# A change to a kernel

A Trainium2 kernel in Tile. Each change is traced through the code before it is run; then its result is given, and at the end why.

## The inputs

From the reference program:

~~~python
D_MODEL = 1024
BATCH = 1
SEQ = 256
DEPTH = 2
PLE_DIM = 256
N_HEADS = 16
HEAD_DIM = 64
ATT_DIM = N_HEADS * HEAD_DIM
NSA_KV_HEADS = 4
NSA_KV_DIM = NSA_KV_HEADS * HEAD_DIM
CMP_BLOCK = 32
CMP_STRIDE = 16
CMP_HIDDEN = 256
SEL_BLOCK = 64
SEL_TOPN = 16
WINDOW = 512
NSA_Q_BLOCK = 64
NSA_PROJ = ATT_DIM + 6 * NSA_KV_DIM + 3 * N_HEADS
MOBA_KV_HEADS = 4
MOBA_KV_DIM = MOBA_KV_HEADS * HEAD_DIM
MOBA_BLOCK = 256
MOBA_TOPK = 3
MOBA_Q_BLOCK = 16
N_GROUPS = 4
EXPERTS_PER_GROUP = 8
N_EXPERTS = N_GROUPS * EXPERTS_PER_GROUP
TOPK_IN_GROUP = 2
D_EXPERT = 128
NORM_EPS = 1e-6
FORCED_SCORE = 1e9
DEPTH_2 = 1
D_MIX = D_MODEL
D_POOL = D_MIX // 2
D_ATTN = D_MIX - D_POOL
POOL_WINDOWS = (2, 4, 8, 16)
N_POOL_GROUPS = len(POOL_WINDOWS)
POOL_GROUP_DIM = D_POOL // N_POOL_GROUPS
N_HEADS_2 = D_ATTN // HEAD_DIM
DILATION_PAIRS = ((128, 1), (512, 4), (2048, 16))
Q_BLOCK = 128
D_PROJ_IN = D_POOL + 3 * D_ATTN
D_FF = 2816
N_MOD = 9
EPS = 1e-6
_drawn_inputs = setup_inputs
def setup_inputs(seed=0):
    out = dict(first_inputs(seed))
    for name, value in second_inputs(seed + 1).items():
        if name != "x":
            out[name + "_2"] = value
    return out
def setup_inputs(seed=0):
    import zlib
    import numpy as np
    out = dict(_drawn_inputs(seed))
    spreads = {}
    factors = {'ln_ple': 2.721,
     'a_ck_pos': 4.009,
     'k_norm_shared': 3.111,
     'b_q_norm': 2.934,
     'moe_b_expert': 3.181,
     'b_ada_2': 4.014,
     'g_ffn1_2': 8.0,
     'g_mix_2': 6.733,
     'pool_scale_2': 8.0,
     'g_ffn2_2': 8.0}
    for name, (base, spread) in spreads.items():
        noise = np.random.default_rng([zlib.crc32(name.encode()), seed]).standard_normal(out[name].shape)
        drawn = base * np.exp(spread * noise) if base else spread * noise
        out[name] = jnp.asarray(drawn.astype(out[name].dtype))
    for name, factor in factors.items():
        out[name] = (out[name] * factor).astype(out[name].dtype)
    return out
~~~

## The kernel

This version passes the check below. Parts that the changes do not touch are left out, as marked.

~~~python
from contextlib import ExitStack, nullcontext
import numpy as np
import concourse.bass as bass
import concourse.tile as tile
from concourse import mybir
F32 = mybir.dt.float32
F32R = mybir.dt.float32r
BF16 = mybir.dt.bfloat16
I32 = mybir.dt.int32
AF = mybir.ActivationFunctionType
OP = mybir.AluOpType
AX = mybir.AxisListType
P = 128
T = 256
D = 1024
KT = 8
EPS = 1e-6
BIG = 1e30
CAP = 32
K = dict(
    raw=9,
    e=7,
    w4=5,
    load_at=[1, 1],
    over_at=1,
    defer=0,
    kinds='rwwrererrrrwrr',
    mid='e',
    recycle=0,
    aside=4,
    aside_ple=1,
    norm_a=1,
# ... lines 33 to 39 stand in the diff
    sw='svvv',
    hp={'rstd': 30, 'silu': 200, 'qn': 100, 'finish': 300, 'split': 60, 'gain': 200},
    keep=[0, 0],
    xlo='g',
    wlo='v',
    head={'nsa': 0, 'ple': 1, 'moba': 0, 'mixer': 1},
    split_first=1,
    w1_early=1,
# ... lines 48 to 52 left out
class Packed:
    def __init__(self):
        self.at, self.n, self.parts = {}, 0, []
    def add(self, name, a):
        a = np.ascontiguousarray(a, dtype=np.float32).reshape(P, -1)
        self.at[name] = (self.n, a.shape[1])
        self.n += a.shape[1]
        self.parts.append(a)
    def array(self):
        return np.ascontiguousarray(np.concatenate(self.parts, axis=1))
def shape_constants():
# ... lines 64 to 66 left out
    c.add("ident", np.eye(P))
    c.add("first_gain", np.zeros((P, KT)))
# ... lines 69 to 76 left out
    c.add("iota", np.tile(np.arange(256)[None], (P, 1)))
    slopes = (2.0 ** (-8.0 * np.arange(1, 17) / 16)).astype(np.float32)
    c.add("slope", np.tile(slopes[None], (P, 1)))
    half = (np.arange(P) // 64)[:, None]
    inv = (np.float64(0.125) / slopes).astype(np.float32)
    c.add("qsc", inv[2 * np.arange(8)[None] + half])
    slopes2 = (2.0 ** (-np.arange(1.0, 9.0))).astype(np.float32)
    inv2 = (0.125 / slopes2).astype(np.float32)
    c.add("qsc2", inv2[2 * np.arange(4)[None] + half])
    mult = ((dist <= 128).astype(np.float32) + (dist % 4 == 0) + (dist % 16 == 0)) * (dist >= 0)
# ... lines 87 to 115 left out
def lay_out(inp):
    a = {k: np.asarray(v) for k, v in inp.items()}
    c, m, _, _ = shape_constants()
# ... lines 119 to 140 left out
    bias = np.concatenate([a["moe_b_group"], np.full((2, 4), -BIG, np.float32), a["moe_b_expert"]], axis=1)
# ... lines 142 to 171 left out
class Block:
    def __init__(self, ctx, tc, A, out, c_at, m_at, s_at, dbg=None):
        self.tc, self.nc, self.A, self.out = tc, tc.nc, A, out
# ... lines 175 to 179 left out
        self.split_p = pool("split", 4)
# ... lines 181 to 183 left out
        self.st = pool("stat", 2)
# ... lines 185 to 197 left out
    def engine(self, c):
        return dict(v=self.nc.vector, g=self.nc.gpsimd)[c]
# ... lines 200 to 205 left out
    def w4(self, shape, dtype=F32):
        t = self.w4p.tile(shape, dtype, tag="w4", name="w4")
        return t
# ... lines 209 to 211 left out
    def psa(self, shape):
        t = self.pa.tile(shape, F32, tag="a", name="a")
        return t
    def psb(self, shape):
        t = self.pb.tile(shape, F32, tag="b", name="b")
        return t
    def c(self, name, lo=0, hi=None):
        o, n = self.c_at[name]
        return self.consts[:, o + lo:o + (n if hi is None else hi)]
    def s(self, name, lo=0, hi=None):
        o, n = self.s_at[name]
        return self.small[:, o + lo:o + (n if hi is None else hi)]
    def inline(self, ins, line="tail"):
        self.tc.stamp_issue_order_token(ins.ins, line)
        return ins
    def copy(self, out, in_, scale=None):
        self.flip ^= 1
        if scale is not None and self.flip:
            self.nc.scalar.activation(out, in_, AF.Identity, scale=scale)
        elif scale is not None:
            self.nc.vector.tensor_scalar(out, in_, scale, None, op0=OP.mult)
        elif self.flip:
            self.nc.scalar.activation(out, in_, AF.Copy)
        else:
            self.nc.vector.tensor_copy(out, in_)
    def unit(self, name, off, n, parts=1):
        src = self.A[name]
        r = self.raw.tile([P, 2048], F32, tag="raw", name="raw")
        m = n // parts
        for i in range(parts):
# ... lines 242 to 244 left out
    def halves(self, raw, n, k):
        nc = self.nc
        m = n // 2
        for i in range(2):
            hi = self.split_p.tile([P, 1024], F32R, tag="hi", name="hi")
            lo = self.split_p.tile([P, 1024], F32R, tag="lo", name="lo")
            pieces = 2 if self.fine and not i else 1
            for j in range(pieces):
                o = m // pieces
                sl, at = slice(j * o, j * o + o), slice(i * m + j * o, i * m + j * o + o)
                eng = nc.vector if self.aside == 0 or j < pieces - 1 else nc.gpsimd
                with self.ahead_by("split"):
                    nc.scalar.activation(hi[:, sl], raw[:, at], AF.Copy)
                    eng.tensor_tensor(lo[:, sl], raw[:, at], hi[:, sl], op=OP.subtract)
            self.fine = False
            self.aside = max(self.aside - 1, 0)
            yield (i * (k // 2), hi[:, :m].rearrange("p (k n) -> p k n", k=k // 2),
                   lo[:, :m].rearrange("p (k n) -> p k n", k=k // 2))
    def parts(self, hi, lo, src, engine=None):
        self.nc.scalar.activation(hi, src, AF.Copy)
        (engine or self.nc.vector).tensor_tensor(lo, src, hi, op=OP.subtract)
    def mm3(self, out, l, r, start, stop, **kw):
        mm = self.nc.tensor.matmul
        mm(out, l[0], r[0], start=start, stop=False, **kw)
        mm(out, l[0], r[1], start=False, stop=False, **kw)
        mm(out, l[1], r[0], start=False, stop=stop, **kw)
    def rsqrt(self, y, v, n):
        nc = self.nc
# ... lines 273 to 288 stand in the diff
    def square_new(self, ci, t):
        if ci + t == 0:
# ... lines 291 to 297 stand in the diff
            if self.squares is not None:
                ss = self.squares[:, tiles[0]:tiles[0] + n]
            else:
                ss = self.stat([P, n, 2], "ss")
                for half in range(2):
# ... lines 303 to 311 stand in the diff
        for j in range(2):
            for t in range(2):
                self.nc.tensor.transpose(ps[:, j, t * P:(t + 1) * P], src[:, t, (2 * k + j) * P:(2 * k + j + 1) * P],
                                         self.ident)
        return ps
    def gained_T(self, gains, head):
        nc = self.nc
        if not head:
            outs = [(self.e([P, KT, T], F32R), self.e([P, KT, T], F32R)) for _ in gains]
            ps = [self.psb([P, 2, T]) for _ in range(KT // 2)]
            for t in range(2):
                for kk in range(KT):
                    nc.tensor.transpose(ps[kk // 2][:, kk % 2, t * P:(t + 1) * P], self.h[:, t, kk * P:(kk + 1) * P],
                                        self.ident)
            for g, (hi, lo) in zip(gains, outs):
                for kk in range(KT):
                    p = ps[kk // 2][:, kk % 2]
                    self.last = nc.scalar.activation(hi[:, kk], p, AF.Identity, scale=g[:, kk:kk + 1])
                    nc.vector.scalar_tensor_tensor(lo[:, kk], p, g[:, kk:kk + 1], hi[:, kk], op0=OP.mult, op1=OP.subtract)
            return outs
        with self.ahead_by("gain"):
            outs = [(self.e([P, KT, T], F32R), self.e([P, KT, T], F32R)) for _ in gains]
            ps = [[self.psb([P, 4, P]) for _ in range(2)] for _ in range(2)]
            def evacuate(t, g, hi, lo):
                sl = slice(t * P, (t + 1) * P)
                for kk in range(KT):
                    p, by = ps[t][kk // 4][:, kk % 4], g[:, kk:kk + 1]
                    self.last = nc.scalar.activation(hi[:, kk, sl], p, AF.Identity, scale=by)
                    nc.vector.scalar_tensor_tensor(lo[:, kk, sl], p, by, hi[:, kk, sl], op0=OP.mult, op1=OP.subtract)
            for t in range(2):
                for kk in range(KT):
                    nc.tensor.transpose(ps[t][kk // 4][:, kk % 4], self.h[:, t, kk * P:(kk + 1) * P], self.ident)
# ... lines 344 to 348 left out
    def modulated_T(self, gain, shift, fill, head=True):
        nc = self.nc
        hi, lo = self.e([P, KT, T], F32R), self.e([P, KT, T], F32R)
        r = [None, None]
        with self.ahead_by("mod"):
            if head:
                for t in range(2):
                    sl = slice(t * P, (t + 1) * P)
                    r[t] = self.rstd([t])
# ... lines 358 to 361 left out
                    pr = self.psa([P, P])
# ... lines 363 to 373 left out
        for rows, ps in self.copies:
# ... lines 375 to 377 left out
    def dense(self, x, name, widths, put, off=0, K=KT, tail=False, between=(), first=None, after=None, head=False):
        for ci, w in enumerate(widths):
# ... lines 380 to 385 left out
            for u in range(K // 4):
                if first:
                    parts = first.pop(0)
                else:
                    parts = self.halves(self.unit(name, off, 4 * w), 4 * w, 4)
# ... lines 391 to 408 left out
        ps = [self.psb([P, 2, T]) for _ in range(2)]
# ... lines 410 to 423 left out
        sl = slice(ci * 512, ci * 512 + 512)
# ... lines 425 to 475 left out
    def put_k(self, idx, ps, gain):
        nc = self.nc
        for hf, eng in ((0, "s"), (1, "v")):
            sl = slice(64 * hf, 64 * hf + 64)
            dst = self.KB[idx // 4][sl, idx % 4:idx % 4 + 2, hf, :]
# ... lines 481 to 486 left out
    def softmax_T(self, j, kb, QT, slopes, dist, mult, gate):
        nc = self.nc
        with self.ahead_by("soft"):
# ... lines 490 to 520 left out
            pT = self.pp_p.tile([P, 2, 3 * P], F32, tag="pT", name="pT")
# ... lines 522 to 528 left out
    def attend(self, oT, pT, v, start, stop):
        mm = self.nc.tensor.matmul
# ... lines 531 to 534 left out
    def compress(self, two):
# ... lines 536 to 568 left out
        nc.scalar.activation(x2, x2, AF.Tanh, scale=float(np.sqrt(2.0 / np.pi)))
        nc.vector.scalar_tensor_tensor(x2, x2, 1.0, hid, op0=OP.add, op1=OP.mult)
        ps = self.psb([P, 2, P])
# ... lines 572 to 577 left out
        for f in range(2):
            nc.scalar.activation(hk[:, f, :, 0:16], ps[:, f, 0:64].rearrange("p (g n) -> p g n", g=4), AF.Copy,
                                 scale=0.5)
# ... lines 581 to 594 left out
        ss = self.stat([P, 1], "kcs")
        nc.scalar.activation(junk, pk, AF.Square, accum_out=ss)
# ... lines 597 to 602 left out
        ps = self.psb([P, 4, 32])
# ... lines 604 to 608 left out
    def compressed_softmax(self, c, QT, gates, PC):
        nc = self.nc
        pT = self.psb([P, 2, T])
# ... lines 612 to 636 left out
    def nsa(self):
        nc = self.nc
        first = [self.unit("w_a_in", 0, 2048, 2)]
# ... lines 640 to 643 left out
        first = [self.halves(raw, 2048, 4) for raw in first]
# ... lines 645 to 663 left out
        def put_win(ci, t, ps):
# ... lines 665 to 670 left out
            nc.scalar.activation(g, g, AF.Tanh, scale=0.5)
            nc.vector.tensor_scalar(g, g, 0.5, 0.5, op0=OP.mult, op1=OP.add)
        compress = self.compress(two)
        off = self.dense(x, "w_a_in", [512], put_sel, off, after=lambda: next(compress))
        next(compress)
        self.KB = [self.keys() for _ in range(2)]
        self.k_T(0, ks, self.s("a_k_norm1"))
        kw = self.w4([P, 2, 256])
# ... lines 679 to 681 left out
        QT = self.e([P, 8, T])
        aT = None
        def pair(j):
            g = j // 2
            oT = self.psb([P, T])
            for br in range(2):
                pT = self.softmax_T(j, self.KB[br][:, g], QT, self.slopes, self.c("dist"), None,
                                    gates[:, :, 2 * j:2 * j + 2, 1 + br])
                self.attend(oT, pT, lambda t, hh: V[:, br, t, 64 * g:64 * g + 64], br == 0, False)
# ... lines 691 to 694 left out
            self.parts(aT[0][:, j], aT[1][:, j], oT)
        self.ada_start()
        q = [self.w4([P, 2, 512]) for _ in range(2)]
# ... lines 698 to 703 left out
        aT = (self.e([P, KT, T], F32R), self.e([P, KT, T], F32R))
        for j in range(8):
            pair(j)
            if j == K["norm_a"]:
                self.q_norm(q[1])
            if j == K["early_a"]:
                self.q_T(QT, 1, q[1], qg)
                self.compressed_softmax(1, QT, gates, PC)
# ... lines 712 to 717 stand in the diff
        xk, xq = self.gained_T([self.s("kv_norm"), self.s("ln_mix1")], K["head"]["moba"])
        r = self.rstd()
        k = self.w4([P, 2, 256])
        V = self.e([P, 2, 256])
        def put_kv(ci, t, ps):
            self.copy(k[:, t], ps[:, 0:256], r[:, t:t + 1])
            self.copy(V[:, t], ps[:, 256:512], r[:, t:t + 1])
        self.dense(xk, "w_kv", [512], put_kv, head=K["head"]["moba"])
# ... lines 726 to 728 left out
        QT = self.e([P, 8, T])
        off = 0
        q = [self.w4([P, 2, 512]) for _ in range(2)]
# ... lines 732 to 736 left out
        aT = (self.e([P, KT, T], F32R), self.e([P, KT, T], F32R))
        for j in range(8):
            g = j // 2
            oT = self.psb([P, T])
            pT = self.softmax_T(j, self.KB[0][:, g], QT, self.slopes, self.c("dist"), None, None)
            self.attend(oT, pT, lambda t, hh: V[:, t, 64 * g:64 * g + 64], True, True)
            self.parts(aT[0][:, j], aT[1][:, j], oT)
            if j == K["norm_b"]:
                self.q_norm(q[1])
            if j == K["early_b"]:
                self.q_T(QT, 1, q[1], qg)
# ... lines 748 to 756 stand in the diff
            o, n = self.m_at["tri"]
            nc.sync.dma_start(tri, self.A["mixc"][:, o:o + n])
            nc.vector.tensor_copy(self.tri, tri)
            self.eoff = self.cp.tile([P, 32], BF16, name="eoff")
            nc.vector.tensor_scalar(self.eoff, self.c("iota", 0, 32), CAP / P, None, op0=OP.mult)
        bias = self.stat([P, 40], "rb", bufs=1)
        b = self.A["bias"]
        nc.sync.dma_start(bias, bass.AP(tensor=b.tensor, offset=b.offset + 40 * i, ap=[[0, P], [1, 40]]))
        wr = self.s(f"router{i}").rearrange("p (k n) -> p k n", n=40)
        nc.gpsimd.tensor_tensor(wr, wr, self.s(f"ln_ffn{i}")[:, :, None].to_broadcast([P, KT, 40]), op=OP.mult)
        t = dict(bias=bias, wr=wr)
        for name, shape, dt in (("L", [P, 2, 40], F32), ("gm", [P, 2, 8], F32), ("gi", [P, 2, 8], mybir.dt.uint32),
                                ("geq", [P, 2, 4], F32), ("le", [P, 2, 4, 8], F32), ("top", [P, 2, 8], F32),
                                ("ix", [P, 2, 8], mybir.dt.uint32), ("fx", [P, 2, 2], F32), ("OH", [P, 2, 2, 32], F32),
                                ("Mb", [P, 2, 32], BF16), ("sl", [P, 2, 2, 32], F32), ("slot", [P, 2, 2], F32),
                                ("over", [P, 2, 2], F32), ("rr2", [P, 2], F32)):
            t[name] = self.stat(shape, name, dt, bufs=1)
# ... lines 774 to 833 stand in the diff
        nc.vector.reciprocal(w[:, :, 0], den)
        nc.vector.tensor_tensor(w[:, :, 1], w[:, :, 0], ex, op=OP.mult)
        pc = self.psb([P, 32])
        for t in range(2):
            nc.tensor.matmul(pc, self.ones_b, Mb[:, t], start=(t == 0), stop=(t == 1))
        full = self.stat([P, 32], "full", bufs=1)
        nc.vector.tensor_scalar(full, pc, CAP + 0.5, None, op0=OP.is_ge)
        n_full = self.stat([P, 1], "nfull", bufs=1)
        nc.vector.tensor_reduce(n_full, full, axis=AX.X, op=OP.add)
        n_full_i = self.stat([P, 1], "nfulli", I32, bufs=1)
        nc.vector.tensor_copy(n_full_i, n_full)
        first = self.next_full(full)
        return w, full, n_full_i, first
# ... lines 847 to 853 stand in the diff
        ahead, held = {}, []
        pending = [(gq, pp, u) for gq in range(4) for pp in range(2) for u in range(4)]
        def pump(kind):
            if hold:
                held.append(kind)
            elif pending:
                load(*pending.pop(0), dict(r="raw", e="e", w="w4")[kind])
        hold = []
        kept = [] if K["defer"] else [(K["load_at"][0] + (K["load_at"][1] > 1), 0, 0)]
        def load(gq, pp, u, where="raw"):
            at = (4 * (8 * i + 2 * gq + pp) + u) * P * 2048
            if where == "w4":
                src = self.A["moe_gu"]
                wg = []
                for kk in range(2):
                    t = self.w4([P, 4, 256])
                    nc.sync.dma_start(t, bass.AP(tensor=src.tensor, offset=src.offset + at + kk * 1024,
                                                 ap=[[2048, P], [256, 4], [1, 256]]))
                    wg.append(t)
            elif where == "e":
                t = self.e([P, 2, 4, 256])
                src = self.A["moe_gu"]
                nc.sync.dma_start(t, bass.AP(tensor=src.tensor, offset=src.offset + at,
                                             ap=[[2048, P], [1024, 2], [256, 4], [1, 256]]))
                wg = [t[:, kk] for kk in range(2)]
            else:
                t = self.unit("moe_gu", at, 2048).rearrange("p (k x n) -> p k x n", k=2, x=4)
                wg = [t[:, kk] for kk in range(2)]
            ahead[gq, pp, u] = where, wg
# ... lines 883 to 888 stand in the diff
            st[gq] = [G, G1, None, [], None]
        def slots(gq, tiles=(0, 1)):
# ... lines 891 to 900 stand in the diff
            pv = self.psb([P, 2, n])
            for pp in range(2):
                for t in range(2):
                    for c in range(2):
                        nc.tensor.matmul(pv[:, pp], G1[t][:, c, pp * P:(pp + 1) * P], rw[:, t, c], start=(t + c == 0),
                                         stop=(t + c == 2))
                        yield
            sv = self.stat([P, 2, 2], "sv")
            if K["sv"]:
                nc.vector.tensor_reduce(sv, pv.rearrange("p q (h c) -> p q c h", h=2), axis=AX.X, op=OP.add)
            else:
                nc.vector.tensor_copy(sv, pv)
            rr = self.stat([P, 2, 2], "rr")
            nc.vector.tensor_scalar(rr[:, 0], sv[:, :, 0], 0.5, None, op0=OP.mult)
            nc.vector.tensor_tensor(rr[:, 1], sv[:, :, 0], rr[:, 0], op=OP.mult)
            st[gq][4] = sv, rr
            yield
        def gather_tile(gq, k, ps, t):
            G = st[gq][0]
# ... lines 920 to 927 stand in the diff
                self.copy(st[gq][2][:, 2 * k + j], ps[:, j], gain[:, 2 * k + j:2 * k + j + 1])
        def gather(gq, k):
            ps = self.psb([P, 2, 256])
            for t in range(2):
                gather_tile(gq, k, ps, t)
        def gate_up(gq, pp, u, beside=None, bank=None):
            _, _, xg, pgs, _ = st[gq]
            if u == 0:
                pgs.append((bank or self.psa)([P, 2, P]))
            where, wg = ahead.pop((gq, pp, u))
            for kk in range(2):
                k = 2 * u + kk
                for x in range(4):
                    o = pp * P + 32 * x
                    mm = nc.tensor.matmul(pgs[pp][32 * x:32 * x + 32], xg[:, k, o:o + 32], wg[kk][:, x],
                                          start=(k == 0), stop=(k == KT - 1))
                    if gq == 3 and pp:
                        inline(mm)
                    if beside and x % K["svx"] == 0:
                        next(beside, None)
            if where == "raw" and kept and (gq, pp, u) >= kept[0]:
                kept.clear()
            elif where == "raw" or where == "e" and K["recycle"]:
                pump(where[0])
        def weights_down(q8):
            wd = []
            for n in range(2):
                for y in range(2):
                    d = self.split_p.tile([P, 2, 512], F32, tag=("hi", "lo")[y], name="wd")
                    nc.sync.dma_start(d, self.A["moe_dn"][2 * q8 + y, n])
                    wd.append(d)
            return wd
        def finish(gq, pp, wd):
            G, _, _, pgs, (sv, rr) = st[gq]
            with self.ahead_by("finish"):
                pv = self.psb([P, T])
                for t in range(2):
                    nc.tensor.transpose(pv[:, t * P:(t + 1) * P], G[:, t, pp * P:(pp + 1) * P].bitcast(F32), self.ident)
                GT = self.wk.tile([P, T], F32R, tag="GT", name="GT")
                nc.scalar.activation(GT, pv, AF.Copy)
                cw = sv[:, pp, 1:2]
                pg = pgs[pp]
                hb = self.wk.tile([P, P], F32, tag="hb", name="hb", bufs=1)
                nc.scalar.activation(hb, pg[:, 0], AF.Tanh, scale=rr[:, 0, pp:pp + 1])
                nc.vector.scalar_tensor_tensor(hb, hb, 1.0, pg[:, 0], op0=OP.add, op1=OP.mult)
                nc.vector.scalar_tensor_tensor(hb, hb, rr[:, 1, pp:pp + 1], pg[:, 1], op0=OP.mult, op1=OP.mult)
                pt = self.psb([P, P])
                nc.tensor.transpose(pt, hb, self.ident)
# ... lines 976 to 987 left out
        inline = lambda ins: self.inline(ins, f"tail{i}")
        def token_parts(pp):
            G = st[3][0]
# ... lines 991 to 997 left out
        def hidden(gq, pp):
# ... lines 999 to 1006 left out
            with self.ahead_by("finish"):
                pt = self.psb([P, P])
# ... lines 1009 to 1028 left out
        def combine_half(back, n):
            for t in range(2):
# ... lines 1031 to 1034 left out
                inline(self.add_h(n, t, ps))
        def last_group(back, values):
            list(values)
            first_hidden = hidden(3, 0)
            next(first_hidden)
            gate_up(3, 1, 0, None, self.psb)
            gate_up(3, 1, 1)
            hT = next(first_hidden)
# ... lines 1043 to 1045 left out
            GT = [token_parts(pp) for pp in range(2)]
# ... lines 1047 to 1049 left out
            self.gate_first = [list(self.halves(self.unit("w_gate", i * D * D, 2048), 2048, 4))]
            second_hidden = hidden(3, 1)
            next(second_hidden)
            acc = [[self.psa([P, 512]) for _ in range(2)] for _ in range(2)]
            def gathered(pp, n, t):
                for part in range(2):
                    inline(nc.tensor.matmul(acc[t][n], GT[pp][:, t * P:(t + 1) * P], y[pp][part][:, n * 512:(n + 1) * 512],
                                            start=(pp + part == 0), stop=(pp + part == 2)))
            with self.ahead_by("finish"):
                for n in range(2):
                    gathered(0, n, 0)
                hT = next(second_hidden)
                for n in range(2):
                    gathered(0, n, 1)
                y.append(down_products(3, 1, wd[3, 1], hT))
                for t in range(2):
                    for n in range(2):
                        gathered(1, n, t)
                        inline(self.add_h(n, t, acc[t][n]))
        def combine(back):
            with self.ahead_by("combine"):
                for n in range(2):
                    for t in range(2):
                        ps = self.psa([P, 512])
                        for b, (GT, y) in enumerate(back):
                            nc.tensor.matmul(ps, GT[:, t * P:(t + 1) * P], y[:, n * 512:(n + 1) * 512],
                                             start=(b == 0), stop=(b == len(back) - 1))
                        self.add_h(n, t, ps)
        OH, Mb, slot, over, L, gm, top, r = (tab[n] for n in ("OH", "Mb", "slot", "over", "L", "gm", "top", "rr2"))
        def x_hi(half, t):
            sl = slice(half * 512, half * 512 + 512)
# ... lines 1081 to 1087 stand in the diff
                pump(kind)
            for t in range(2):
                x_hi(0, t)
            slots_start(0)
            for g in steps:
                next(g)
        wd = {}
        def load_down(gq, pp):
            wd[gq, pp] = weights_down(8 * i + 2 * gq + pp)
        def step():
            next(steps[0])
        def step_wd():
            step()
            x_hi(1, 0)
            load_down(0, 0)
        none = lambda: None
        between = [start, none, step, none, step_wd]
# ... lines 1105 to 1145 stand in the diff
        for k in range(4):
            gather_tile(0, k, first[k], 1)
# ... lines 1148 to 1153 stand in the diff
            nc.vector.tensor_copy(rw[:, :, :, 0], rb)
            nc.vector.tensor_tensor(rw[:, :, :, 2], rb, rw[:, :, :, 0], op=OP.subtract)
            nc.vector.tensor_copy(rw[:, :, :, 1], w)
            nc.vector.tensor_tensor(rw[:, :, :, 3], w, rw[:, :, :, 1], op=OP.subtract)
        else:
            nc.vector.tensor_copy(rw[:, :, :, 0], r[:, :, None].to_broadcast([P, 2, 2]))
            nc.vector.tensor_copy(rw[:, :, :, 1], w)
        over_n = []
        def point(gq, j):
            if not K["defer"] and [gq, j] == list(K["load_at"]):
                over_n.append(self.overflow_load(i, n_full, first))
        for gq in range(4):
            if K["defer"] and gq == K["over_at"]:
                hold.append(1)
# ... lines 1168 to 1179 left out
            slots(gq + 1)
# ... lines 1181 to 1195 left out
            if gq == K["over_at"]:
                if K["defer"]:
                    over_n.append(self.overflow_load(i, n_full, first, False))
                self.overflow(i, xh, r, w, OH, over, full, over_n[0], first, xT if K["keep"][i] else None)
# ... lines 1200 to 1210 left out
    def next_full(self, full):
        nc = self.nc
        one = self.stat([P, 32], "one", bufs=1)
        f = self.stat([P, 1], "onef", bufs=1)
        ids = self.c("iota", 0, 32)
        nc.vector.scalar_tensor_tensor(one, ids, 1.0, full, op0=OP.add, op1=OP.mult)
        nc.vector.tensor_reduce(f, one, axis=AX.X, op=OP.max)
        nc.vector.tensor_scalar(f, f, -1.0, None, op0=OP.add)
        nc.vector.tensor_scalar(one, ids, f, None, op0=OP.is_equal)
        nc.vector.tensor_tensor(full, full, one, op=OP.subtract)
# ... lines 1221 to 1223 left out
    def overflow_load(self, i, n_full, first, load=True):
# ... lines 1225 to 1230 left out
    def overflow(self, i, xh, r, w, OH, over, full, n, first, xT=None):
        nc = self.nc
        kept = xT is not None
        if not kept:
            xT = self.e([P, KT, T])
            one = self.w4([P, 2, T], F32R)
        with self.tc.If(n > 0):
# ... lines 1238 to 1240 left out
            if not kept:
# ... lines 1242 to 1244 left out
                for k in range(KT // 2):
# ... lines 1246 to 1252 left out
                    for j in range(2):
                        kk = 2 * k + j
# ... lines 1255 to 1258 left out
        with self.tc.If(n > 1):
            with self.tc.For_i(1, n, 1) as _:
                one, ei = self.next_full(full)
                self.whole_load(i, ei)
                self.whole_expert(i, xT, r, w, OH, over, one)
    def whole_load(self, i, ei):
# ... lines 1265 to 1270 left out
        for u in range(4):
            src = self.A["moe_gu"][bass.ds(e4 + 8 * i, 1), u, :, :, bass.ds(e & 3, 1), :]
            nc.sync.dma_start(wg[:, 2 * u:2 * u + 2], src.rearrange("a p k x n -> (a p) k (x n)"))
        for h in range(2):
            src = self.A["moe_dn"][bass.ds(e2 + 16 * i, 1), h, :, bass.ds(e & 1, 1), :]
            nc.sync.dma_start(wd[:, h], src.rearrange("a p x n -> (a p) (x n)"))
    def whole_expert(self, i, xT, r, w, OH, over, one):
        nc = self.nc
        wg, wd = self.whole
        tmp = self.stat([P, 2, 2, 32], "sl", bufs=1)
        nc.vector.tensor_tensor(tmp, OH, one[:, None, None, :].to_broadcast([P, 2, 2, 32]), op=OP.mult)
        mine = self.stat([P, 2, 2], "mine", bufs=1)
        nc.vector.tensor_reduce(mine, tmp, axis=AX.X, op=OP.add)
        nc.vector.tensor_tensor(mine, mine, over, op=OP.mult)
        nc.vector.tensor_tensor(mine, mine, w, op=OP.mult)
        wt = self.stat([P, 2], "wt", bufs=1)
        nc.vector.tensor_reduce(wt, mine, axis=AX.X, op=OP.add)
        pg = self.psb([P, 2, T])
        for m in range(2):
            for k in range(KT):
                nc.tensor.matmul(pg[:, m], wg[:, k, m * P:(m + 1) * P], xT[:, k], start=(k == 0), stop=(k == KT - 1))
        pr = self.psb([P, T])
        for t in range(2):
            nc.tensor.transpose(pr[:, t * P:(t + 1) * P], r[:, t:t + 1].to_broadcast([P, P]), self.ident)
        rb = self.wk.tile([P, T], F32, tag="xn", name="rbo", bufs=4)
        nc.vector.tensor_copy(rb, pr)
        gu = self.w4([P, 2, T])
        nc.vector.tensor_tensor(gu, pg, rb[:, None, :].to_broadcast([P, 2, T]), op=OP.mult)
        hT = self.wk.tile([P, T], F32, tag="xn", name="hTo", bufs=4)
        nc.scalar.activation(hT, gu[:, 0], AF.Tanh, scale=0.5)
        nc.vector.scalar_tensor_tensor(hT, hT, 1.0, gu[:, 0], op0=OP.add, op1=OP.mult)
        nc.vector.scalar_tensor_tensor(hT, hT, 0.5, gu[:, 1], op0=OP.mult, op1=OP.mult)
        for t in range(2):
            for h in range(2):
                sl = slice(h * 512, (h + 1) * 512)
                py = (self.psb if t else self.psa)([P, 512])
                nc.tensor.matmul(py, hT[:, t * P:(t + 1) * P], wd[:, h], start=True, stop=True)
                nc.vector.scalar_tensor_tensor(self.h[:, t, sl], py, wt[:, t:t + 1], self.h[:, t, sl],
                                               op0=OP.mult, op1=OP.add)
    def project_load(self, i):
        src = self.A["w_proj"]
# ... lines 1312 to 1335 stand in the diff
        r = self.rstd()
        rh = self.stat([P, 2], "rh")
        nc.vector.tensor_scalar(rh, r, 0.5, None, op0=OP.mult)
        pp = self.pp
        def put(ci, t, ps):
            sl = slice(ci * 512, (ci + 1) * 512)
            g = self.w4([P, 512])
            nc.scalar.activation(g, ps, AF.Tanh, scale=rh[:, t:t + 1])
            nc.vector.scalar_tensor_tensor(g, g, 1.0, pp[:, t, sl], op0=OP.add, op1=OP.mult)
# ... lines 1345 to 1347 left out
        self.dense(x, "w_gate", [512, 512], put, off=i * D * D, tail=True, head=K["head"]["ple"], first=self.gate_first)
    def ada_start(self):
        nc = self.nc
        sc = self.stat([P, KT], "sc", bufs=1)
        nc.scalar.activation(sc, self.s("c"), AF.Tanh, scale=0.5)
        nc.vector.scalar_tensor_tensor(sc, sc, 1.0, self.s("c"), op0=OP.add, op1=OP.mult)
        self.c32 = self.cp.tile([P, KT, 32], F32, name="c32")
        nc.gpsimd.memset(self.c32, 0.0)
        nc.vector.tensor_scalar(self.c32[:, :, 0], sc, 0.5, None, op0=OP.mult)
        self.mods = self.cp.tile([P, 9, KT], F32, name="mods")
    def ada(self, n, psum, later=False):
        nc = self.nc
        if K["ada_eng"][n] != "p":
            eng = self.engine(K["ada_eng"][n])
            rows = self.w4([P, 512])
            for u in range(2):
                raw = self.unit("w_ada", (2 * n + u) * P * 2048, 2048)
                for c in range(4):
                    w, by = raw[:, c * 512:(c + 1) * 512], self.c32[:, 4 * u + c, 0:1]
                    with self.ahead_by("ada_v"):
                        if u + c:
                            eng.scalar_tensor_tensor(rows, w, by, rows, op0=OP.mult, op1=OP.add)
                        else:
                            eng.tensor_scalar(rows, w, by, None, op0=OP.mult)
            self.waiting.append((n, rows))
            return
        ps = psum([P, 512])
# ... lines 1375 to 1379 left out
        rows = self.w4([P, 512])
        if later:
            self.copies.append((rows, ps))
        else:
            self.copy(rows, ps)
        self.waiting.append((n, rows))
# ... lines 1386 to 1398 left out
    def add_gated(self, i):
        gt = self.w4([P, D])
        for n in range(2):
# ... lines 1402 to 1405 left out
            self.nc.scalar.activation(gt[:, n * 512:(n + 1) * 512], ps.rearrange("p k n -> p (k n)"), AF.Copy,
                                      scale=1.0 if i == 1 else 0.5)
# ... lines 1408 to 1435 left out
        for gi, n in enumerate(FF_GROUPS):
# ... lines 1437 to 1483 left out
    def mixer(self):
        nc = self.nc
        x = self.modulated_T(self.mods[:, 4], self.mods[:, 3], ("mixer", 0), K["head"]["mixer"])
        A = self.A["mixc"]
# ... lines 1488 to 1498 left out
        QT = self.e([P, 4, T])
# ... lines 1500 to 1522 left out
        for j in range(4):
            oT = self.psb([P, T])
            pT = self.softmax_T(j, self.KB[0][:, j], QT, self.slopes2, dm[:, 0:T], dm[:, T:], None)
# ... lines 1526 to 1552 left out
    def run(self):
# ... lines 1554 to 1561 left out
        self.ident = self.c("ident")
        self.ones_b = self.cp.tile([P, P], BF16, name="ones_b")
        nc.vector.memset(self.ones_b, 1.0)
        _, _, self.slopes, self.slopes2 = shape_constants()
# ... lines 1566 to 1583 left out
def build(tc, A, out, c_at, m_at, s_at, dbg=None):
    with ExitStack() as ctx:
        Block(ctx, tc, A, out, c_at, m_at, s_at, dbg).run()
def kernel(**inputs):
# ... lines 1588 to 1591 left out
    A = {k: nc.dram_tensor("in_" + k, v.shape, mybir.dt.from_np(v.dtype), kind="ExternalInput").ap()
# ... lines 1593 to 1598 left out
~~~

## The check

Each version is built for the chip and then run in the instruction-level simulator with its race detector on. The run must end, and the outputs must be finite and agree with the reference within bounds. A version can fail by a data race, a semaphore race, a deadlock, NaN or inf, wrong values, a read of memory that it has not written, or a refusal by the build. The simulator fills memory that was never written with NaN and refuses most reads of bytes that still belong to an earlier tile. Tile gives a tile its slot at its first write; tiles of one tag take their slots in the order in which the code first writes them, while other ready work may be reordered; a deadlock over slots is found when the kernel is built.

## Change 1, to the kernel above

~~~diff
--- before.py
+++ after.py
@@ -33,7 +33,7 @@
     early_a=1,
     norm_b=1,
     early_b=3,
-    proj=3,
+    proj=2,
     fine=1,
     fmod=0,
     ada_eng='pppvpppppppvpppppv',
@@ -273,16 +273,17 @@
         cols = v.shape[-1]
         h = self.stat([P, cols], "nh")
         q = self.stat([P, cols], "nq")
-        nc.vector.tensor_scalar(h, v, -0.5 / n, None, op0=OP.mult)
+        ins = [nc.vector.tensor_scalar(h, v, -0.5 / n, None, op0=OP.mult)]
         guess = 0x5F3759DF + ((n.bit_length() // 2) << 23)
-        nc.vector.tensor_scalar(y.bitcast(I32), v.bitcast(I32), -0.5, float(guess), op0=OP.mult, op1=OP.add)
+        ins.append(nc.vector.tensor_scalar(y.bitcast(I32), v.bitcast(I32), -0.5, float(guess), op0=OP.mult, op1=OP.add))
         for _ in range(3):
             if cols == 1:
-                nc.vector.scalar_tensor_tensor(q, y, h, y, op0=OP.mult, op1=OP.mult)
+                ins.append(nc.vector.scalar_tensor_tensor(q, y, h, y, op0=OP.mult, op1=OP.mult))
             else:
-                nc.vector.tensor_tensor(q, y, y, op=OP.mult)
-                nc.vector.tensor_tensor(q, q, h, op=OP.mult)
-            nc.vector.scalar_tensor_tensor(y, q, 1.5, y, op0=OP.add, op1=OP.mult)
+                ins.append(nc.vector.tensor_tensor(q, y, y, op=OP.mult))
+                ins.append(nc.vector.tensor_tensor(q, q, h, op=OP.mult))
+            ins.append(nc.vector.scalar_tensor_tensor(y, q, 1.5, y, op0=OP.add, op1=OP.mult))
+        return ins
     def square(self, out, t, half):
         junk = self.wk.tile([P, 512], BF16, tag="xn", name="junk", bufs=4)
         self.nc.scalar.activation(junk, self.h[:, t, half * 512:(half + 1) * 512], AF.Square, accum_out=out)
@@ -291,7 +292,7 @@
             self.squares = self.stat([P, 2, 2], "squares", bufs=1)
         with self.ahead_by("rstd"):
             self.square(self.squares[:, t, ci:ci + 1], t, ci)
-    def rstd(self, tiles=(0, 1)):
+    def rstd(self, tiles=(0, 1), line=None):
         nc = self.nc
         n = len(tiles)
         with self.ahead_by("rstd"):
@@ -303,9 +304,12 @@
                     for i, t in enumerate(tiles):
                         self.square(ss[:, i, half:half + 1], t, half)
             v = self.stat([P, n], "ssv")
-            nc.vector.scalar_tensor_tensor(v, ss[:, :, 0], D * EPS, ss[:, :, 1], op0=OP.add, op1=OP.add)
+            first = nc.vector.scalar_tensor_tensor(v, ss[:, :, 0], D * EPS, ss[:, :, 1], op0=OP.add, op1=OP.add)
             r = self.stat([P, n], "rstd")
-            self.rsqrt(r, v, D)
+            steps = self.rsqrt(r, v, D)
+            if line:
+                for ins in [first, *steps]:
+                    self.inline(ins, line)
         return r
     def transposed(self, src, k):
         ps = self.psb([P, 2, T])
@@ -712,6 +716,8 @@
             self.fill("nsa", j)
             if j == K["proj"]:
                 self.project_load(0)
+            if j >= 4:
+                self.project(j - 4)
         self.moe(0, aT, "w_a_out")
     def moba(self):
         nc = self.nc
@@ -748,9 +754,12 @@
             self.fill("moba", j)
             if j == K["proj"]:
                 self.project_load(1)
+            if j >= 4:
+                self.project(j - 4)
         self.moe(1, aT, "w_b_out")
     def route_start(self, i):
         nc = self.nc
+        self.line = f"route{i}"
         if i == 0:
             self.tri = self.cp.tile([P, P], BF16, name="tri")
             tri = self.wk.tile([P, P], F32, tag="xn", name="tri_f", bufs=4)
@@ -774,60 +783,62 @@
         return t
     def route(self, i, xT, t, tab):
         nc = self.nc
+        inline = lambda ins: self.inline(ins, self.line)
         L, gm, gi, eq, le, top, ix, thr, OH, Mb, tmp, slot, over = (
             tab[n][:, t] for n in ("L", "gm", "gi", "geq", "le", "top", "ix", "fx", "OH", "Mb", "sl", "slot", "over"))
         for half in range(2):
             ps = self.psb([P, 4, P])
             for k in range(4):
                 kk = 4 * half + k
-                nc.tensor.transpose(ps[:, k], self.h[:, t, kk * P:(kk + 1) * P], self.ident)
+                inline(nc.tensor.transpose(ps[:, k], self.h[:, t, kk * P:(kk + 1) * P], self.ident))
             dst = xT[:, 4 * half:4 * half + 4, t * P:(t + 1) * P]
             if half:
-                nc.scalar.activation(dst, ps, AF.Copy)
+                inline(nc.scalar.activation(dst, ps, AF.Copy))
             else:
-                nc.vector.tensor_copy(dst, ps)
+                inline(nc.vector.tensor_copy(dst, ps))
                 yield
-        r = self.rstd([t])
+        r = self.rstd([t], self.line)
         yield
         pt = self.psa([P, 40])
         for k in range(KT):
-            nc.tensor.matmul(pt, xT[:, k, t * P:(t + 1) * P], tab["wr"][:, k], start=(k == 0), stop=(k == KT - 1))
-        nc.vector.scalar_tensor_tensor(L, pt, r, tab["bias"], op0=OP.mult, op1=OP.add)
-        nc.vector.max(gm, L[:, 0:8])
-        nc.vector.max_index(gi, gm, L[:, 0:8])
-        nc.vector.tensor_tensor(eq, self.c("iota", 0, 4), gi[:, 0:1].to_broadcast([P, 4]), op=OP.not_equal)
-        nc.vector.scalar_tensor_tensor(le, eq[:, :, None].to_broadcast([P, 4, 8]), -3e38,
-                                       L[:, 8:40].rearrange("p (g e) -> p g e", g=4), op0=OP.mult, op1=OP.add)
+            inline(nc.tensor.matmul(pt, xT[:, k, t * P:(t + 1) * P], tab["wr"][:, k], start=(k == 0), stop=(k == KT - 1)))
+        inline(nc.vector.scalar_tensor_tensor(L, pt, r, tab["bias"], op0=OP.mult, op1=OP.add))
+        inline(nc.vector.max(gm, L[:, 0:8]))
+        inline(nc.vector.max_index(gi, gm, L[:, 0:8]))
+        inline(nc.vector.tensor_tensor(eq, self.c("iota", 0, 4), gi[:, 0:1].to_broadcast([P, 4]), op=OP.not_equal))
+        inline(nc.vector.scalar_tensor_tensor(le, eq[:, :, None].to_broadcast([P, 4, 8]), -3e38,
+                                       L[:, 8:40].rearrange("p (g e) -> p g e", g=4), op0=OP.mult, op1=OP.add))
         lt = le.rearrange("p g e -> p (g e)")
-        nc.vector.max(top, lt)
-        nc.vector.max_index(ix, top, lt)
-        nc.vector.tensor_tensor(OH, self.c("iota", 0, 32)[:, None, :].to_broadcast([P, 2, 32]),
-                                ix[:, 0:2, None].to_broadcast([P, 2, 32]), op=OP.is_equal)
-        nc.vector.tensor_tensor(Mb, OH[:, 0], OH[:, 1], op=OP.add)
-        nc.vector.tensor_scalar(thr, ix[:, 0:2], float(CAP), CAP - 0.5, op0=OP.mult, op1=OP.add)
-        nc.vector.tensor_copy(tab["rr2"][:, t:t + 1], r)
+        inline(nc.vector.max(top, lt))
+        inline(nc.vector.max_index(ix, top, lt))
+        inline(nc.vector.tensor_tensor(OH, self.c("iota", 0, 32)[:, None, :].to_broadcast([P, 2, 32]),
+                                ix[:, 0:2, None].to_broadcast([P, 2, 32]), op=OP.is_equal))
+        inline(nc.vector.tensor_tensor(Mb, OH[:, 0], OH[:, 1], op=OP.add))
+        inline(nc.vector.tensor_scalar(thr, ix[:, 0:2], float(CAP), CAP - 0.5, op0=OP.mult, op1=OP.add))
+        inline(nc.vector.tensor_copy(tab["rr2"][:, t:t + 1], r))
         yield
         pr = self.psb([P, 32])
-        nc.tensor.matmul(pr, self.ones_b, self.eoff, start=True, stop=False)
+        inline(nc.tensor.matmul(pr, self.ones_b, self.eoff, start=True, stop=False))
         if t:
-            nc.tensor.matmul(pr, self.ones_b, tab["Mb"][:, 0], start=False, stop=False)
-        nc.tensor.matmul(pr, self.tri, Mb, start=False, stop=True)
+            inline(nc.tensor.matmul(pr, self.ones_b, tab["Mb"][:, 0], start=False, stop=False))
+        inline(nc.tensor.matmul(pr, self.tri, Mb, start=False, stop=True))
         for c in range(2):
-            nc.vector.tensor_tensor_reduce(out=tmp[:, c], in0=OH[:, c], in1=pr, scale=1.0, scalar=0.0,
-                                           op0=OP.mult, op1=OP.add, accum_out=slot[:, c:c + 1])
-        nc.vector.tensor_tensor(over, slot, thr, op=OP.is_ge)
-        nc.vector.scalar_tensor_tensor(slot, over, 1e6, slot, op0=OP.mult, op1=OP.add)
+            inline(nc.vector.tensor_tensor_reduce(out=tmp[:, c], in0=OH[:, c], in1=pr, scale=1.0, scalar=0.0,
+                                           op0=OP.mult, op1=OP.add, accum_out=slot[:, c:c + 1]))
+        inline(nc.vector.tensor_tensor(over, slot, thr, op=OP.is_ge))
+        inline(nc.vector.scalar_tensor_tensor(slot, over, 1e6, slot, op0=OP.mult, op1=OP.add))
         yield
     def route_rest(self, i, Mb, L, gm, top):
         nc = self.nc
+        inline = lambda ins: self.inline(ins, self.line)
         eg = self.stat([P, 2, 4], "eg", bufs=1)
-        nc.vector.tensor_tensor(eg, L[:, :, 0:4], gm[:, :, 0:1].to_broadcast([P, 2, 4]), op=OP.subtract)
+        inline(nc.vector.tensor_tensor(eg, L[:, :, 0:4], gm[:, :, 0:1].to_broadcast([P, 2, 4]), op=OP.subtract))
         nc.scalar.activation(eg, eg, AF.Exp)
         gw = self.stat([P, 2], "gw", bufs=1)
-        nc.vector.tensor_reduce(gw, eg, axis=AX.X, op=OP.add)
+        inline(nc.vector.tensor_reduce(gw, eg, axis=AX.X, op=OP.add))
         w = self.cp.tile([P, 2, 2], F32, name=f"moe_w{i}")
         ex = self.stat([P, 2], "ex", bufs=1)
-        nc.vector.tensor_tensor(ex, top[:, :, 1], top[:, :, 0], op=OP.subtract)
+        inline(nc.vector.tensor_tensor(ex, top[:, :, 1], top[:, :, 0], op=OP.subtract))
         nc.scalar.activation(ex, ex, AF.Exp)
         den = self.stat([P, 2], "dn", bufs=1)
         nc.vector.scalar_tensor_tensor(den, ex, 1.0, gw, op0=OP.add, op1=OP.mult)
@@ -847,7 +858,6 @@
     def moe(self, i, aT, w_out):
         nc = self.nc
         gain = self.s(f"ln_ffn{i}")
-        embedding = self.project_parts(i)
         xT = self.e([P, KT, T])
         xh = [self.e([P, 2, D], F32R), None]
         tab = self.route_start(i)
@@ -883,6 +893,7 @@
         rw = self.stat([P, 2, 2, 4], "rw", F32R, bufs=1) if K["sv"] else self.stat([P, 2, 2, 2], "rw", bufs=1)
         slg = self.stat([P, 4, 2, 2], "slg", bufs=1)
         st = {}
+        routed = lambda ins: self.inline(ins, self.line)
         def slots_start(gq):
             G = self.pp_p.tile([P, 2, 256], F32R, tag="pT", name="G")
             G1 = [self.pp_p.tile([P, 2, 256], F32R if K["sv"] else F32, tag="p", name="G1") for _ in range(2)]
@@ -891,10 +902,18 @@
             G, G1 = st[gq][:2]
             for t in tiles:
                 at = slg[:, gq, t] if gq else slot[:, t]
-                nc.vector.tensor_scalar(G1[t][:, 0], self.c("iota"), at[:, 0:1], None, op0=OP.is_equal)
-                nc.vector.scalar_tensor_tensor(G[:, t], self.c("iota"), at[:, 1:2], G1[t][:, 0],
-                                               op0=OP.is_equal, op1=OP.add)
-                nc.gpsimd.tensor_tensor(G1[t][:, 1], G[:, t], G1[t][:, 0], op=OP.subtract)
+                mark = (lambda ins: ins) if gq else routed
+                mark(nc.vector.tensor_scalar(G1[t][:, 0], self.c("iota"), at[:, 0:1], None, op0=OP.is_equal))
+                mark(nc.vector.scalar_tensor_tensor(G[:, t], self.c("iota"), at[:, 1:2], G1[t][:, 0],
+                                                    op0=OP.is_equal, op1=OP.add))
+                if gq:
+                    slots_second(gq, t)
+        def slots_second(gq, t):
+            G, G1 = st[gq][:2]
+            eng = nc.gpsimd if gq else nc.vector
+            one = eng.tensor_tensor(G1[t][:, 1], G[:, t], G1[t][:, 0], op=OP.subtract)
+            if not gq:
+                routed(one)
         def slot_values(gq):
             G1 = st[gq][1]
             n = 4 if K["sv"] else 2
@@ -920,8 +939,10 @@
             for j in range(2):
                 sl = slice((2 * k + j) * P, (2 * k + j + 1) * P)
                 for part in range(2):
-                    nc.tensor.matmul(ps[:, j], xh[part][:, t, sl], G[:, t], start=(t + j + part == 0),
-                                     stop=(t + part == 2), skip_group_check=True)
+                    mm = nc.tensor.matmul(ps[:, j], xh[part][:, t, sl], G[:, t], start=(t + j + part == 0),
+                                          stop=(t + part == 2), skip_group_check=True)
+                    if not gq:
+                        routed(mm)
             if t and st[gq][2] is None:
                 st[gq][2] = self.e([P, KT, 256])
             for j in range(2 * t):
@@ -1081,7 +1102,7 @@
             nc.scalar.activation(xh[0][:, t, sl], self.h[:, t, sl], AF.Copy)
         def x_lo(half, t):
             sl = slice(half * 512, half * 512 + 512)
-            self.engine(K["xlo"]).tensor_tensor(xh[1][:, t, sl], self.h[:, t, sl], xh[0][:, t, sl], op=OP.subtract)
+            routed(nc.vector.tensor_tensor(xh[1][:, t, sl], self.h[:, t, sl], xh[0][:, t, sl], op=OP.subtract))
         steps = [self.route(i, xT, t, tab) for t in range(2)]
         def start():
             for kind in K["kinds"]:
@@ -1105,41 +1126,27 @@
         self.dense(aT, w_out, [512, 512], self.add_h, tail=True, between=between)
         self.dump(("h1", "h4")[i], self.h)
         xh[1] = self.e([P, 2, D], F32R)
-        hi, lo = ([self.split_p.tile([P, D], F32R, tag=tag, name=tag) for _ in range(2)] for tag in ("hi", "lo"))
-        def w_parts(n):
-            for k in range(2):
-                sl = slice(n * 512, (n + 1) * 512)
-                self.parts(hi[k][:, sl], lo[k][:, sl], self.w_proj[:, k, sl], self.engine(K["wlo"]))
-        w_parts(0)
-        project = self.project(embedding, hi, lo)
+        next(steps[1])
         next(steps[0])
+        x_hi(1, 1)
+        slots(0, [0])
+        x_lo(0, 0)
         next(steps[1])
-        slots(0, [0])
-        for t, half in ((0, 0), (0, 1), (1, 0)):
-            x_lo(half, t)
-        w_parts(1)
-        next(project)
-        next(steps[1])
-        x_hi(1, 1)
-        x_lo(1, 1)
-        next(project)
         first = []
-        def first_gather(k):
-            first.append(self.psb([P, 2, 256]))
-            gather_tile(0, k, first[k], 0)
-        first_gather(0)
-        first_gather(1)
+        for k in range(4):
+            first.append((self.psb if k < 2 else self.psa)([P, 2, 256]))
+        for half in range(2):
+            if half:
+                x_lo(1, 0)
+            for k in range(2 * half, 2 * half + 2):
+                gather_tile(0, k, first[k], 0)
+        for kind in K["mid"][:1]:
+            pump(kind)
         next(steps[1])
         st[0][2] = self.e([P, KT, 256])
         slots(0, [1])
-        next(project)
-        next(project)
-        for kind in K["mid"][:1]:
-            pump(kind)
-        first_gather(2)
-        first_gather(3)
-        for gq in range(1, 4):
-            nc.vector.tensor_scalar(slg[:, gq], slot, -256.0 * gq, None, op0=OP.add)
+        for half in range(2):
+            x_lo(half, 1)
         load_down(0, 1)
         for kind in K["mid"][1:]:
             pump(kind)
@@ -1148,6 +1155,10 @@
             if k:
                 gate_up(0, 0, k - 1)
         gate_up(0, 0, 3)
+        for t in range(2):
+            slots_second(0, t)
+        for gq in range(1, 4):
+            nc.vector.tensor_scalar(slg[:, gq], slot, -256.0 * gq, None, op0=OP.add)
         w, full, n_full, first = self.route_rest(i, Mb, L, gm, top)
         if K["sv"]:
             rb = r[:, :, None].to_broadcast([P, 2, 2])
@@ -1312,24 +1323,17 @@
         self.w_proj = self.e([P, 2, D])
         self.nc.sync.dma_start(self.w_proj, bass.AP(tensor=src.tensor, offset=src.offset + i * P * 2048,
                                                     ap=[[2048, P], [1024, 2], [1, 1024]]))
-    def project_parts(self, i):
-        nc = self.nc
-        x = self.w4([P, 2, 2, T], F32R)
-        f = self.w4([P, 2, T])
-        nc.sync.dma_start(f, self.A["pT"][i].rearrange("k p t -> p k t"))
-        self.parts(x[:, 0], x[:, 1], f)
-        return x
-    def project(self, x, hi, lo):
+        self.pT = self.w4([P, 2, T])
+        self.nc.sync.dma_start(self.pT, self.A["pT"][i].rearrange("k p t -> p k t"))
         self.pp = self.e([P, 2, D])
-        for t in range(2):
-            sl = slice(t * P, (t + 1) * P)
-            for n in range(2):
-                ps = self.psa([P, 512])
-                ns = slice(n * 512, (n + 1) * 512)
-                for k in range(2):
-                    self.mm3(ps, (x[:, 0, k, sl], x[:, 1, k, sl]), (hi[k][:, ns], lo[k][:, ns]), k == 0, k == 1)
-                self.nc.scalar.activation(self.pp[:, t, ns], ps, AF.Copy, scale=0.5)
-                yield
+    def project(self, q):
+        t, n = divmod(q, 2)
+        ns = slice(n * 512, (n + 1) * 512)
+        ps = self.psa([P, 512])
+        for k in range(2):
+            self.nc.tensor.matmul(ps, self.pT[:, k, t * P:(t + 1) * P], self.w_proj[:, k, ns], start=(k == 0),
+                                  stop=(k == 1))
+        self.nc.scalar.activation(self.pp[:, t, ns], ps, AF.Copy, scale=0.5)
     def ple(self, i):
         nc = self.nc
         x, = self.gained_T([self.s(f"ln_ple{i}")], K["head"]["ple"])
~~~

### Trace

1. The diff, in order.
- `proj=2` moves `project_load` one head earlier.
- `rsqrt` returns its instructions; `rstd` stamps them on an optional line.
- `nsa` and `moba` call `project(j - 4)` for j = 4..7 (tags w4, e, a).
- `route_start` sets `self.line`. `route` and part of `route_rest` are stamped.
- `moe` drops `project_parts`.
- `slots` is divided, with `slots_second` writing `G1[t][:, 1]`. Gather matmuls of gq 0 are stamped.
- `x_lo` goes from GpSimd to VectorE.
- The section after `dense` is reordered: `w_parts` is gone, and `first` becomes two b tiles and two a tiles.
- The `slg` writes move after `gate_up(0, 0, 3)`.
- `project` uses plain F32 matmuls on `self.pT`, a w4 tile, and `self.w_proj`.

2. New names in the projection: who writes before the first read? At j = 2 the load fills `self.w_proj` (e, 2 × 1024 × 4 = 8192 B) and `self.pT` (w4, 2 × 256 × 4 = 2048 B), and creates `self.pp`. q = 0 at j = 4 gives t = 0, n = 0, columns 0..511. q = 1 gives t 0, n 1; q = 2 gives t 1, n 0; q = 3 at j = 7 gives t 1, n 1. All four quarters of `pp` are written before `ple` reads `pp[:, t, sl]`. The 0.5 scale is kept. The load is traced two heads before the first matmul, so the read depends on the DMA.

3. Operands of that matmul: stationary [128, 128] F32, moving [128, 512] F32, output 512 fp32, one bank of 2 KiB. Both operands are F32, as in `gate_up` and `whole_expert`. K is 2 × 128 = 256, with start at k = 0 and stop at k = 1. One fp32 product replaces three split ones, so accuracy should not fall below the split form. No half-written F32R operand is left over.

4. e slots (7). In the late attention heads the visible holders are QT, V if it is an e tile, aT0, aT1, `w_proj` and, from j = 4, `pp`: six. Left-out lines may add one that is dead by then. During `dense`: aT0, aT1, `pp`, xT, xh[0] and the two e loads of `kinds='rwwrererrrrwrr'` make 7. `w_proj` was last read at j = 7, so its slot is back. The former count was also 7, with `w_proj` in the place of `pp`.

5. e slots after `dense`. aT0 and aT1 end with its last matmuls. `xh[1]` takes one and the `mid='e'` load, now placed before `st[0][2]`, takes the other. Then xg needs an eighth unless xT is dead. Is it? xT is read by the router matmuls of t = 0 (in `step_wd`) and t = 1 (third `next(steps[1])`), both traced before xg; `keep=[0, 0]` means no later reader. xg takes xT's slot, and the set is `pp`, xh0, xh1, e, e, mid, xg = 7. No wait points at a later reader.

6. w4 slots (5). Three w kinds take six tiles. Formerly x and f stood in front; now pT is released after j = 7. Five load tiles fit and the sixth waits for `gate_up(0, 0, 1)`, whose inputs are already loaded by u = 1, and whose tiles nothing after the sixth must precede. During attention pT holds one slot beside q[0], q[1] and ada rows. q[1] is consumed by `early_a=1` in `nsa` and `early_b=3` in `moba`. In `moba` this is q[1], pT and the q[0] remainder, up to three, plus rows. When the rows in `self.waiting` are consumed is on left-out lines; this is the least certain count.

7. Generator positions. `start` brings both to yield 1; `step` and `step_wd` bring steps[0] to 3. After `dense`: `next(steps[1])` gives 2 (second half and rstd, on a complete `h`), `next(steps[0])` gives 4, so `slot[:, 0]` exists before `slots(0, [0])`. Then steps[1] goes to 3 and to 4 before `slots(0, [1])`. The t = 1 rank matmul reads `tab["Mb"][:, 0]`, written at steps[0]'s third yield. All precede.

8. Do gathers read xh[1] before it is written? k = 0, 1 cover columns 0..511, preceded by `x_lo(0, 0)`. k = 2, 3 cover 512..1023, preceded by `x_lo(1, 0)` in `if half`. For t = 1, both `x_lo(half, 1)` precede `gather_tile(0, k, first[k], 1)`. xh[0] is complete: `x_hi(0, t)` in `start`, `x_hi(1, 0)` in `step_wd`, `x_hi(1, 1)` before the first `x_lo`. Every quarter is covered.

9. PSUM. `first` holds two b tiles and two a tiles open across t. `gained_T` takes four live b tiles and `acc` four live a tiles, so each pool holds at least four. Across the open groups come pr (b, third) and, at k = 1, pgs from `psa` (third). The t = 1 router tile pt is allocated before `first`. Under the flags, start is set once per bank, at t = j = part = 0; j = 1 finds clear bits and overwrites, and t = 1 adds. The Trainium skill's page on PSUM allows just this: only the first matmul in the bank clears, and the later group uses disjoint columns. No other tile enters those banks in between.

10. `G1[t][:, 1]` is written late. Who reads it? Only `slot_values`, through `G1[t][:, c, ...]`, which needs `rw`, filled after `slots_second(0, t)`. gather reads only `G[:, t]`. For gq ≥ 1 `slots` calls `slots_second` itself. `slg` is read by `slots(gq)` for gq ≥ 1, traced after its new place. VectorE and GpSimd work on SBUF only here.

11. Can the stamped line form a cycle? Stamps follow creation order, also in `rstd`, where `[first, *steps]` is that order. Dependencies and slot releases in steps 4 to 9 all point backwards in the same order, the sixth w4 tile excepted; that DMA is unstamped and its releaser `gate_up(0, 0, 1)` does not need it. Gq 0 gathers carry the route line and gq 3 gate matmuls the tail line, so none is stamped with both. `self.line` is set by `route_start` before any `routed` call.

12. Removed blocks: `w_parts` took two hi and two lo tiles; without them `load_down(0, 0)` and `load_down(0, 1)` take four of each of the 4 slots, the first dense splits being released by matmuls. `project_parts` leaves no reader behind. `wlo` and `xlo` are merely unused.

13. Weighing: no ordering or value fault appears. The riskiest new access is the early xg/mid order on the seven e slots, closed by the last xT read in the third `next(steps[1])`. What remains is w4 pressure on unseen lines during attention, which could only show as a deadlock at build. The forecast is that the version passes.

Verdict before the run: it passes the check (chance of passing: 80 in 100).

### Result

The version passed the check.

## Why change 1 passed

A near version read memory that it had not written, or went out of bounds:

~~~text
RuntimeError: Attempt to read data for sbuf tensor e_2131 (id: 338) accessed memory that's potentially conflicting with
  - e_933 (line 204, 
~~~

From that version to this one:

~~~diff
--- before.py
+++ after.py
@@ -1138,5 +1138,5 @@
         for half in range(2):
             if half:
-                x_lo(0, 1)
+                x_lo(1, 0)
             for k in range(2 * half, 2 * half + 2):
                 gather_tile(0, k, first[k], 0)
@@ -1147,5 +1147,5 @@
         slots(0, [1])
         for half in range(2):
-            x_lo(1, half)
+            x_lo(half, 1)
         load_down(0, 1)
         for kind in K["mid"][1:]:
~~~

`xh[1]` is a fresh e tile filled in four quarters by `x_lo(half, t)`, while the tile-0 gathers already read it. `gather_tile(0, k, first[k], 0)` takes columns `(2 * k + j) * P`. k = 0, 1 read 0..511 of t = 0, written by `x_lo(0, 0)`; k = 2, 3 read 512..1023, written by `x_lo(1, 0)` under `if half:`. The loop `x_lo(half, 1)` fills both t = 1 quarters before the t = 1 gathers.

The near version called `x_lo(0, 1)` under `if half:`, with the arguments exchanged, so it wrote columns 0..511 of t = 1. Its later loop `x_lo(1, half)` did write `x_lo(1, 0)`, but only after k = 2, 3 had read that quarter. Each quarter was written once, one of them too late.

Tile orders a read after writes already traced; a later write cannot supply it. The slot's bytes there were still those of an earlier tile: the message names `e_2131` against `e_933`, likely `xh[1]` and a former tenant of its slot. The deciding rule, no read of bytes that still belong to an earlier tile, comes from the check and the message; the order comes from the code. The near version's fault would feed stale low parts to the gather on a chip (not run).

The trace in hindsight. The forecast was right. Step 8 decided it: it matches every quarter of `xh[1]` with its writer before the reader, exactly where the near version broke. Step 5 miscounts in "t = 1 (third `next(steps[1])`)" unless the `next(g)` in `start` is counted: of the three `next(steps[1])` calls printed after `dense`, the second runs the t = 1 router matmuls and the third the rank matmuls. Step 13 repeats it: "the last xT read in the third `next(steps[1])`"; by the printed calls it is the second. The seven e tiles recount correctly, and xT is still dead before `st[0][2]`. Steps 4 and 6 rested partly on left-out lines for e and w4 holders; the pass settles that the build found no slot deadlock. Step 13 named the e slots as riskiest rather than the quarter order.

To carry over. When a tile is filled piecewise by a helper such as `x_lo(half, t)` and its writes are moved between its readers, match each reader's tile index and columns to a write traced earlier; that every piece is written once somewhere is not enough.
